# A change to a kernel

A Trainium2 kernel in Tile. Each change is traced through the code before it is run; then its result is given, and at the end why.

## The inputs

From the reference program:

~~~python
D_MODEL = 1024
BATCH = 1
SEQ = 512
DEPTH = 2
GRID_W = 64
CTX_LEN = 256
N_MIXERS = 3
FFN_HIDDEN = -(-8 * D_MODEL // (3 * 256)) * 256
CONV_WIDTH = 3
MLA_HEADS = D_MODEL // 64
MLA_Q_LORA = 3 * D_MODEL // 4
MLA_KV_LORA = D_MODEL // 4
MLA_NOPE = 64
MLA_ROPE = 32
MLA_V = 64
DIFF_HEADS = 8
DIFF_HEAD_DIM = D_MODEL // (2 * DIFF_HEADS)
ROPE_THETA = 10000.0
NORM_EPS = 1e-6
Q_BLOCK = 128
kernel_name = 'hybrid_conv_mla_diffattn_dit_trunk'
_drawn_inputs = setup_inputs
def setup_inputs(seed: int = 0) -> dict:
    key = jax.random.key(seed)
    ks = iter(jax.random.split(key, 40))
    def nrm(shape, scale):
        return jax.random.normal(next(ks), shape, jnp.float32) * scale
    def gain(shape):
        return 1.0 + 0.02 * jax.random.normal(next(ks), shape, jnp.float32)
    n_a, n_b, n_c = (len(range(k, DEPTH, N_MIXERS)) for k in range(N_MIXERS))
    d, f = D_MODEL, FFN_HIDDEN
    return {
        'x': nrm((BATCH, SEQ, d), 1.0),
        'c': nrm((BATCH, d), 1.0),
        'ctx': nrm((BATCH, CTX_LEN, d), 1.0),
        'c_ctx': nrm((d,), 1.0),
        'norm_mix_g': gain((DEPTH, d)),
        'norm_ffn_g': gain((DEPTH, d)),
        'mod_w': nrm((DEPTH, d, 6 * d), 0.5 * d ** -0.5),
        'mod_b': nrm((DEPTH, 6 * d), 0.02),
        'ffn_w_gate': nrm((DEPTH, d, f), d ** -0.5),
        'ffn_w_up': nrm((DEPTH, d, f), d ** -0.5),
        'ffn_w_down': nrm((DEPTH, f, d), f ** -0.5),
        'conv_w_in': nrm((n_a, d, 3 * d), d ** -0.5),
        'conv_k': nrm((n_a, CONV_WIDTH, d), CONV_WIDTH ** -0.5),
        'conv_b': nrm((n_a, d), 0.02),
        'conv_w_out': nrm((n_a, d, d), d ** -0.5),
        'mla_w_in': nrm((n_b, d, MLA_Q_LORA + MLA_KV_LORA + MLA_ROPE), d ** -0.5),
        'mla_q_norm_g': gain((n_b, MLA_Q_LORA)),
        'mla_w_q_up': nrm((n_b, MLA_Q_LORA, MLA_HEADS * (MLA_NOPE + MLA_ROPE)), MLA_Q_LORA ** -0.5),
        'mla_kv_norm_g': gain((n_b, MLA_KV_LORA)),
        'mla_w_kv_up': nrm((n_b, MLA_KV_LORA, MLA_HEADS * (MLA_NOPE + MLA_V)), MLA_KV_LORA ** -0.5),
        'mla_qn_nope_g': gain((n_b, MLA_NOPE)),
        'mla_qn_rope_g': gain((n_b, MLA_ROPE)),
        'mla_kn_nope_g': gain((n_b, MLA_NOPE)),
        'mla_kn_rope_g': gain((n_b, MLA_ROPE)),
        'mla_w_out': nrm((n_b, MLA_HEADS * MLA_V, d), (MLA_HEADS * MLA_V) ** -0.5),
        'diff_w_in': nrm((n_c, d, 3 * d), d ** -0.5),
        'diff_qn_g': gain((n_c, DIFF_HEAD_DIM)),
        'diff_kn_g': gain((n_c, DIFF_HEAD_DIM)),
        'diff_lq1': nrm((n_c, DIFF_HEAD_DIM), 0.1),
        'diff_lk1': nrm((n_c, DIFF_HEAD_DIM), 0.1),
        'diff_lq2': nrm((n_c, DIFF_HEAD_DIM), 0.1),
        'diff_lk2': nrm((n_c, DIFF_HEAD_DIM), 0.1),
        'diff_sub_g': gain((n_c, 2 * DIFF_HEAD_DIM)),
        'diff_w_out': nrm((n_c, d, d), d ** -0.5),
    }
def setup_inputs(seed=0):
    import zlib
    import numpy as np
    out = dict(_drawn_inputs(seed))
    spreads = {}
    factors = {'ctx': 6.031,
     'norm_mix_g': 4.44,
     'norm_ffn_g': 22.414,
     'conv_b': 40.728,
     'mla_q_norm_g': 42.394,
     'mla_kv_norm_g': 47.364,
     'mla_qn_nope_g': 48.391,
     'mla_qn_rope_g': 64.0,
     'mla_kn_nope_g': 60.196,
     'mla_kn_rope_g': 64.0}
    for name, (base, spread) in spreads.items():
        noise = np.random.default_rng([zlib.crc32(name.encode()), seed]).standard_normal(out[name].shape)
        drawn = base * np.exp(spread * noise) if base else spread * noise
        out[name] = jnp.asarray(drawn.astype(out[name].dtype))
    for name, factor in factors.items():
        out[name] = (out[name] * factor).astype(out[name].dtype)
    return out
~~~

## The kernel

This version passes the check below. Parts that the changes do not touch are left out, as marked.

~~~python
import math
from contextlib import ExitStack
import numpy as np
import concourse.bass as bass
import concourse.tile as tile
from concourse import mybir
from concourse.masks import make_identity
from concourse._compat import with_exitstack
F32 = mybir.dt.float32
F32R = mybir.dt.float32r
I32 = mybir.dt.int32
AF = mybir.ActivationFunctionType
ALU = mybir.AluOpType
AX = mybir.AxisListType
PSUM = bass.MemoryType.PSUM
P = 128
D = 1024
ND = D // P
TL, TC = 512, 256
T = TL + TC
LAT, CTX = slice(0, TL), slice(TL, T)
HA, HB = slice(0, TL // 2), slice(TL // 2, TL)
STREAMS = (CTX, LAT)
FF = 2816
NJ = FF // P
QL, KVL = 768, 256
NH, DN, DR, DV = 16, 64, 32, 64
DH = DN + DR
NT = T // P
NTL = TL // P
EPS = 1e-6
UMAX = 1024
URGENT = 200
GROUPS = [(0, 2), (2, 6), (6, 10), (10, 14), (14, 18), (18, 22)]
V_NMIX, V_NFFN, V_MODB, V_CK, V_CB, V_QG, V_KVG, V_CT = 0, 16, 32, 128, 152, 160, 166, 168
V_QN, V_KN = 184, 185
V_ALL = 186
R_QN, R_QR, R_KN, R_KR, R_C, R_CC = 0, 64, 96, 160, 192, 1216
R_ALL = 2240
def width(s):
    return s.stop - s.start
@with_exitstack
def tile_trunk(ctx, tc, hT, cols, rows, rope, mod0, modw, cin, cout, gu, dn0, dn1, dnt, kvin, qin,
               kvup, qup, wo3, wout, out):
    nc = tc.nc
    ctx.enter_context(tc.manual_schedule(engines={mybir.EngineType.PE, mybir.EngineType.SP}))
    base = ctx.enter_context(tc.tile_pool(name="base", bufs=1))
    hid = ctx.enter_context(tc.tile_pool(name="hid", bufs=1))
    ones = base.tile([P, 1], F32, name="ones")
    nc.gpsimd.memset(ones, 1.0 / D)
    ident = base.tile([P, P], F32, name="ident")
    make_identity(nc, ident)
    col = base.tile([P, V_ALL], F32, name="col")
    nc.sync.dma_start(out=col, in_=cols)
    h = base.tile([P, ND, TL], F32, name="h")
    M = base.tile([P, 2, 2, 6, ND], F32, name="M")
    G = base.tile([P, 2, 2, 2, ND], F32, name="G")
    rowb = base.tile([P, R_C], F32, name="rowb")
    nc.gpsimd.dma_start(out=rowb, in_=rows[0:R_C].partition_broadcast(P))
    rtab = base.tile([P, 2, 2, NTL, DR], F32, name="rtab")
    gq = base.tile([P, 1], F32, name="gq")
    nc.gpsimd.dma_start(out=rtab[:, 0], in_=rope)
    nc.gpsimd.tensor_scalar(out=gq, in0=col[:, V_QN:V_QN + 1], scalar1=DH ** -0.5, scalar2=None, op0=ALU.mult)
    nc.gpsimd.tensor_tensor(out=gq, in0=gq, in1=col[:, V_KN:V_KN + 1], op=ALU.mult)
    for i, off in ((1, R_KR), (0, R_QR)):
        g = rowb[:, off:off + DR]
        nc.gpsimd.tensor_tensor(out=rtab[:, i, 0], in0=rtab[:, 0, 0],
                                in1=g.unsqueeze(1).to_broadcast([P, NTL, DR]), op=ALU.mult)
        for b in range(2):
            nc.gpsimd.tensor_tensor(
                out=rtab[:, i, 1].rearrange("p t (a b e) -> p t a b e", a=2, b=2)[:, :, :, b],
                in0=rtab[:, 0, 1].rearrange("p t (a b e) -> p t a b e", a=2, b=2)[:, :, :, b],
                in1=g.rearrange("p (a b e) -> p a b e", a=2, b=2)[:, :, 1 - b].unsqueeze(1)
                .to_broadcast([P, NTL, 2, DR // 4]), op=ALU.mult)
    def vcol(off, n):
        return col[:, off:off + n]
    def modb(layer):
        return col[:, V_MODB + 48 * layer:V_MODB + 48 * layer + 48].rearrange("p (s j) -> p s j", s=6)
    nhalf = base.tile([P, 24], F32, name="nhalf")
    nc.gpsimd.memset(nhalf, -0.5)
    def rsqrt(y, x):
        shape = x.shape
        e = nhalf[:, :1]
        for _ in shape[2:]:
            e = e.unsqueeze(1)
        nc.gpsimd.tensor_tensor(out=y, in0=x, in1=e.to_broadcast(list(shape)), op=ALU.pow)
    def rsqrt_v(y, x, t):
        nc.vector.tensor_scalar(out=y.bitcast(I32), in0=x.bitcast(I32), scalar1=-0.5,
                                scalar2=float(0x5f3759df), op0=ALU.mult, op1=ALU.add)
        for _ in range(3):
            nc.vector.tensor_tensor(out=t, in0=y, in1=y, op=ALU.mult)
            nc.vector.scalar_tensor_tensor(out=t, in0=t, scalar=-0.5, in1=x, op0=ALU.mult, op1=ALU.mult)
            nc.vector.scalar_tensor_tensor(out=y, in0=t, scalar=1.5, in1=y, op0=ALU.add, op1=ALU.mult)
    def table(func, x):
        d = base.tile([P, 1], F32, tag="dummy", name="dummy")
        nc.scalar.activation(out=d, in_=x, func=func)
    def mm3(ps, pairs):
        n = len(pairs)
        for i, ((wh, wl), (xh, xl)) in enumerate(pairs):
            nc.tensor.matmul(ps, wh, xh, start=i == 0, stop=False)
            nc.tensor.matmul(ps, wh, xl, start=False, stop=False)
            nc.tensor.matmul(ps, wl, xh, start=False, stop=i == n - 1)
    class Weights:
        def __init__(self, raw, hl, umax=UMAX):
            self.raw, self.hl, self.todo, self.ready, self.ahead = raw, hl, [], [], 2
            self.eng = nc.vector
            self.umax = umax
        def add(self, ap, n):
            self.todo.append((ap, n))
        def _issue(self, eng=None):
            ap, n = self.todo.pop(0)
            r = self.raw.tile([P, self.umax], F32, tag="wr", name="wr")
            nc.sync.dma_start(out=r[:, :n], in_=ap)
            w = self.hl.tile([P, 2, self.umax], F32R, tag="wh", name="wh")
            nc.scalar.copy(out=w[:, 0, :n], in_=r[:, :n])
            (eng or self.eng).tensor_tensor(out=w[:, 1, :n], in0=r[:, :n], in1=w[:, 0, :n].bitcast(F32),
                                             op=ALU.subtract)
            self.ready.append(w)
        def fill(self):
            while len(self.ready) <= self.ahead and self.todo:
                self._issue()
        def get(self):
            self.fill()
            return self.ready.pop(0)
    def wtile(w, per, k, sl):
        b = k * per
        return w[:, 0, b + sl.start:b + sl.stop], w[:, 1, b + sl.start:b + sl.stop]
    M8 = slice(0, P)
    def mod_apply(layer, sub, stream):
        g = vcol((V_NMIX, V_NFFN)[sub] + 8 * layer, 8)
        nc.vector.scalar_tensor_tensor(out=G[:, layer, stream, sub], in0=M[:, layer, stream, 3 * sub + 1],
                                       scalar=1.0, in1=g, op0=ALU.add, op1=ALU.mult)
    class Norm:
        def __init__(self, layer, sub, hof, acc, tmp, ps):
            self.l, self.s, self.hof, self.acc, self.tmp, self.ps = layer, sub, hof, acc, tmp, ps
            self.x, self.r = {}, {}
        def sq(self, j, st):
            n = width(st)
            if j == 0:
                nc.scalar.activation(out=self.acc[:, st], in_=self.hof(j, st), func=AF.Square)
            else:
                t = self.tmp.tile([P, TL], F32, tag="sq", name="sq")
                nc.scalar.activation(out=t[:, :n], in_=self.hof(j, st), func=AF.Square)
                eng = nc.gpsimd if j < ND - 1 and (self.l or self.s or st is CTX) else nc.vector
                eng.tensor_tensor(out=self.acc[:, st], in0=self.acc[:, st], in1=t[:, :n], op=ALU.add)
        def ms(self, st):
            n = width(st) // P
            ms = self.ps.tile([P, TL], F32, tag="ps", name="ms")
            for t in range(n):
                nc.tensor.matmul(ms[:, t:t + 1], self.acc[:, st.start + t * P:st.start + (t + 1) * P], ones,
                                 start=True, stop=True)
            x = self.tmp.tile([P, 3, 4], F32, tag="rs", name="rs")
            nc.vector.tensor_scalar(out=x[:, 0, :n], in0=ms[:, :n], scalar1=EPS, scalar2=None, op0=ALU.add)
            rsqrt(x[:, 1, :n], x[:, 0, :n])
            self.x[st.start] = x
        def rb(self, st, keep=None):
            n = width(st)
            rb = self.ps.tile([P, TL], F32, tag="ps", name="rb")
            for t in range(n // P):
                nc.tensor.matmul(rb[:, t * P:(t + 1) * P],
                                 self.x[st.start][:, 1, t:t + 1].to_broadcast([P, P]), ident, start=True, stop=True)
            if keep is not None:
                nc.scalar.copy(out=keep[:, st], in_=rb[:, :n])
                self.r[st.start] = keep[:, st]
            else:
                self.r[st.start] = rb[:, :n]
        def apply(self, j, st, ah, al):
            n = width(st)
            s = 1 if st is CTX else 0
            rb = self.r[st.start]
            g = G[:, self.l, s, self.s, j:j + 1]
            sh = M[:, self.l, s, 3 * self.s, j:j + 1]
            u = self.tmp.tile([P, TL], F32, tag="u", name="u")
            nc.vector.scalar_tensor_tensor(out=u[:, :n], in0=self.hof(j, st), scalar=g, in1=rb,
                                           op0=ALU.mult, op1=ALU.mult)
            nc.scalar.activation(out=ah[:, j, st], in_=u[:, :n], func=AF.Identity, bias=sh)
            nc.vector.scalar_tensor_tensor(out=al[:, j, st], in0=u[:, :n], scalar=sh,
                                           in1=ah[:, j, st].bitcast(F32), op0=ALU.add, op1=ALU.subtract)
    def unit_mm(ps, w, ah, al, st):
        n = width(st)
        mm3(ps[:, :n], [(wtile(w, P, k, M8), (ah[:, k, st], al[:, k, st])) for k in range(ND)])
    def mm_k(ps, w, k, ah, al, st):
        wh, wl = wtile(w, P, k, M8)
        nc.tensor.matmul(ps, wh, ah[:, k, st], start=k == 0, stop=False)
        nc.tensor.matmul(ps, wh, al[:, k, st], start=False, stop=False)
        nc.tensor.matmul(ps, wl, ah[:, k, st], start=False, stop=k == ND - 1)
    def first_units(W, n, ah, al, pspool, norm, early):
        ws = [W.get() for _ in range(n)]
        full = [pspool.tile([P, TL], F32, tag="ps", name="pu") for _ in range(n)]
        res = [{LAT.start: p} for p in full]
        for e, st in enumerate(early):
            for i in range(n):
                if st is CTX:
                    res[i][CTX.start] = pspool.tile([P, TL], F32, tag="ps", name="pu")
# ... lines 195 to 205 left out
    def unit(W, ah, al, pspool, streams):
        w = W.get()
        res = {}
        for st in streams:
            res[st.start] = pspool.tile([P, TL], F32, tag="ps", name="pu")
            unit_mm(res[st.start], w, ah, al, st)
        return res
    class Down:
        def __init__(self, W, groups, pspool, streams, upd):
            self.W, self.groups, self.ps, self.streams, self.upd = W, groups, pspool, streams, upd
        def args(self, gi):
            K = self.groups[gi][1] - self.groups[gi][0]
            mper = 8 // K
            return K, mper, mper * P
        def mtile(self, w, m, st, chunks, K, mper, cols):
            ps = self.ps.tile([P, TL], F32, tag="ps", name="pd")
            n = width(st)
            lo = (m % mper) * P
            mm3(ps[:, :n], [(wtile(w, cols, k, slice(lo, lo + P)),
                             (chunks[k][:, 0, st], chunks[k][:, 1, st])) for k in range(K)])
            self.upd(m, st, ps[:, :n])
        def run(self, gi, chunks):
            K, mper, cols = self.args(gi)
            for u in range(8 // mper):
                w = self.W.get()
                for m in range(u * mper, (u + 1) * mper):
                    for st in self.streams:
                        self.mtile(w, m, st, chunks, K, mper, cols)
        def k_outer(self, gi, ws, chunks, st, ms):
            K, mper, cols = self.args(gi)
            n = width(st)
            part = [self.ps.tile([P, TL], F32, tag="ps", name="pk")[:, :n] for _ in ms]
# ... lines 238 to 280 left out
    def ffn(W, layer, ah, al, pspool, tmp, streams, upd, units, each, finish):
# ... lines 282 to 284 left out
        def elementwise(j, g, u):
            sg = tmp.tile([P, T], F32, tag="sg", name="sg")
            for st in streams:
                nc.scalar.activation(out=sg[:, st], in_=g[st.start][:, :width(st)], func=AF.Silu)
            for st in streams:
                nc.vector.tensor_tensor(out=sg[:, st], in0=sg[:, st], in1=u[st.start][:, :width(st)],
                                        op=ALU.mult)
            hc = hid.tile([P, 2, T], F32R, tag="hc", name="hc", bufs=6)
            nc.scalar.copy(out=hc[:, 0, full], in_=sg[:, full])
            nc.vector.tensor_tensor(out=hc[:, 1, full], in0=sg[:, full], in1=hc[:, 0, full].bitcast(F32),
                                    op=ALU.subtract)
            chunks[j] = hc
# ... lines 297 to 306 left out
    def ffn_units(W, layer, dn):
        gi = 0
        for j in range(NJ):
            W.add(gu[layer, j, 0], 1024)
            W.add(gu[layer, j, 1], 1024)
            if j == GROUPS[gi][1]:
                for u in range(4 if gi else 2):
                    W.add(dn[gi - 1, u] if gi else dnt[layer, u], 1024)
                gi += 1
        for u in range(4):
            W.add(dn[gi - 1, u], 1024)
    stA = ExitStack()
    stPA = ExitStack()
    psA = stPA.enter_context(tc.tile_pool(name="psA", bufs=8, space=PSUM))
    stE = ExitStack()
    early = stE.enter_context(tc.tile_pool(name="early", bufs=2, side="right"))
    wraw = stA.enter_context(tc.tile_pool(name="wrawA", bufs=3))
    whl = stA.enter_context(tc.tile_pool(name="whlA", bufs=4))
    tmp = stA.enter_context(tc.tile_pool(name="tmpA", bufs=2))
    one = stA.enter_context(tc.tile_pool(name="oneA", bufs=1))
    W = Weights(wraw, whl)
# ... lines 328 to 340 left out
    hctx = one.tile([P, ND, TC], F32, tag="hctx", name="hctx")
    acc = one.tile([P, T], F32, name="acc")
    def hof(j, st):
        return hctx[:, j, :] if st is CTX else h[:, j, st]
    cs = one.tile([P, ND, 2], F32, name="cs")
    nc.scalar.activation(out=cs, in_=vcol(V_CT, 16).rearrange("p (k c) -> p k c", c=2), func=AF.Silu)
    csp = one.tile([P, ND, 32], F32, name="csp")
    nc.gpsimd.memset(csp, 0.0)
    nc.gpsimd.tensor_copy(out=csp[:, :, :2], in_=cs)
    norm = Norm(0, 0, hof, acc, tmp, psA)
    for i in range(4):
        nc.sync.dma_start(out=hctx[:, 2 * i:2 * i + 2], in_=hT[:, 2 * i:2 * i + 2, CTX])
# ... lines 353 to 357 left out
    def mod0_load(q):
        for c in range(4):
            if q % 2 and c > 1:
                mw = early.tile([P, 2, 4, P], F32, tag="modr", name="mw")
            else:
                mw = hid.tile([P, 2, 4, P], F32, tag="hc", name="mw", bufs=6)
            nc.sync.dma_start(out=mw, in_=mod0[q, c])
            mws[q, c] = mw
    psm = {}
    def mod0_mm(q, cs_):
        if 0 in cs_:
            psm[q] = psA.tile([P, TL], F32, tag="ps", name="psm")
        for c in cs_:
            for k in range(2):
                for g in range(4):
                    nc.tensor.matmul(psm[q][32 * g:32 * g + 32, :P], csp[:, 2 * c + k], mws[q, c][:, k, g],
                                     start=c == 0 and k == 0, stop=c == 3 and k == 1, tile_position=(0, 32 * g))
    def mod0_apply(q):
        mrow = tmp.tile([P, P], F32, tag="mrow", name="mrow", bufs=1)
        nc.vector.tensor_copy(out=mrow, in_=psm[q][:, :P])
        psmt = psA.tile([P, TL], F32, tag="ps", name="psmt")
        nc.tensor.transpose(psmt[:, :P], mrow, ident)
        js = slice(2 * q, 2 * q + 2)
        view = psmt[:, :P].rearrange("p (s j r) -> p s j r", s=2, j=2)
        for st in range(2):
            nc.vector.tensor_tensor(out=M[:, 0, st, 0:2, js], in0=view[:, :, :, st], in1=modb(0)[:, 0:2, js],
                                    op=ALU.add)
            nc.vector.scalar_tensor_tensor(out=G[:, 0, st, 0, js], in0=M[:, 0, st, 1, js], scalar=1.0,
                                           in1=vcol(V_NMIX, 8)[:, js], op0=ALU.add, op1=ALU.mult)
    rkeep = tmp.tile([P, T], F32, tag="sg", name="rkeep")
    ah = one.tile([P, ND, T], F32R, tag="a0", name="ah")
    al = one.tile([P, ND, T], F32R, tag="a1", name="al")
# ... lines 390 to 404 left out
    pu = [{st.start: psA.tile([P, TL], F32, tag="ps", name="pu") for st in STREAMS} for _ in range(3)]
    def apply_q(q):
        for j in (2 * q, 2 * q + 1):
            for st in STREAMS:
                norm.apply(j, st, ah, al)
    def conv_k(k):
        for i in range(3):
            for st in STREAMS:
                mm_k(pu[i][st.start][:, :width(st)], ws3[i], k, ah, al, st)
    def mod0_q(q):
        mod0_mm(q, range(4))
        mod0_apply(q)
        apply_q(q)
# ... lines 418 to 431 left out
    cb = early.tile([P, 2, D], F32, name="cb", bufs=1)
    nc.sync.dma_start(out=cb, in_=rows[R_C:R_C + 2 * D].partition_broadcast(P).rearrange("p (s d) -> p s d", s=2))
    nc.scalar.activation(out=cb, in_=cb, func=AF.Silu)
    modlist = [(0, s, j, 2) for s in (2, 3, 4, 5) for j in range(ND)]
    modlist += [(1, s, j, 2) for s in (0, 1) for j in range(ND)]
    modlist += [(1, s, j, 1) for s in (2, 3, 4, 5) for j in range(ND)]
    mod_at = [0]
    junk = early.tile([P, D], F32, name="junk", bufs=1)
    def mod_step(n):
        for _ in range(n):
            if mod_at[0] >= len(modlist):
                return
            l, s, j, ns = modlist[mod_at[0]]
            r = early.tile([P, D], F32, tag="modr", name="modr")
            nc.sync.dma_start(out=r, in_=modw[mod_at[0]])
            for st in range(ns):
                nc.vector.tensor_tensor_reduce(out=junk, in0=r, in1=cb[:, st], scale=1.0, scalar=0.0,
                                               op0=ALU.mult, op1=ALU.add,
                                               accum_out=M[:, l, st, s, j:j + 1])
            mod_at[0] += 1
            if j == ND - 1:
                for st in range(ns):
                    nc.vector.tensor_tensor(out=M[:, l, st, s], in0=M[:, l, st, s], in1=modb(l)[:, s],
                                            op=ALU.add)
                    if s in (1, 4):
                        mod_apply(l, s // 3, st)
    ck = vcol(V_CK, 24).rearrange("p (w j) -> p w j", w=3)
    zts = [one.tile([P, T + 4], F32, tag=f"z{i}", name=f"z{i}") for i in range(2)]
# ... lines 460 to 462 left out
    def conv_elementwise(j, c, u, b):
        z = zts[j % 2]
        cS = tmp.tile([P, T], F32, tag="sg", name="cS")
        y = early.tile([P, T + 2], F32, tag="y", name="y", bufs=1)
# ... lines 467 to 471 left out
        n = T + 2
        nc.scalar.activation(out=y, in_=z[:, 0:n], func=AF.Identity, scale=ck[:, 0, j:j + 1],
                             bias=vcol(V_CB, 8)[:, j:j + 1])
        nc.vector.scalar_tensor_tensor(out=y, in0=z[:, 1:n + 1], scalar=ck[:, 1, j:j + 1], in1=y,
# ... lines 476 to 478 left out
        gS = tmp.tile([P, T], F32, tag="sg", name="gS")
# ... lines 480 to 483 left out
        hc = hid.tile([P, 2, T], F32R, tag="hc", name="hc", bufs=6)
# ... lines 485 to 487 left out
    def updater(layer, s):
        def upd(m, st, ps):
            n = width(st)
            i = 1 if st is CTX else 0
            nc.vector.scalar_tensor_tensor(out=hof(m, st), in0=ps, scalar=M[:, layer, i, s, m:m + 1],
                                           in1=hof(m, st), op0=ALU.mult, op1=ALU.add)
        return upd
    chunks = []
    norm = Norm(0, 1, hof, acc, tmp, psA)
    down = Down(W, [(0, 4), (4, 8)], psA, STREAMS, updater(0, 2))
    for j in range(ND):
        trio = [units.pop(0) if units else unit(W, ah, al, psA, STREAMS) for _ in range(3)]
        chunks.append(conv_elementwise(j, *trio))
        mod_step((5,5,5,5,4,4,4,0)[j])
# ... lines 502 to 504 left out
    ah = one.tile([P, ND, T], F32R, tag="a0", name="ah")
    al = one.tile([P, ND, T], F32R, tag="a1", name="al")
    down.last_two(1, chunks, norm, ah, al)
    units = first_units(W, 3, ah, al, psA, norm, (CTX, HA))
    norm = Norm(1, 0, hof, acc, tmp, psA)
    nxt = []
    def finish(down, gi, chunks):
        nxt.append(one.tile([P, ND, T], F32R, tag="a0", name="ah"))
        nxt.append(one.tile([P, ND, T], F32R, tag="a1", name="al"))
        down.last_two(gi, chunks, norm, *nxt)
    ffn(W, 0, ah, al, psA, tmp, STREAMS, updater(0, 5), units, lambda j: mod_step((0,0,3)[min(j, 2)]), finish)
    ah, al = nxt
    stE.close()
    op = ctx.enter_context(tc.tile_pool(name="op", bufs=1, side="right"))
    o = op.tile([P, ND, TL], F32, name="o")
    def tok(t):
        return slice(t * P, (t + 1) * P)
    def mm3_tok(ps, w, per, k0, ks, t, first, last, xh, xl, sl):
        for k in ks:
            wh, wl = wtile(w, per, k - k0, sl)
            nc.tensor.matmul(ps, xh(k, t), wh, start=k == first, stop=False)
            nc.tensor.matmul(ps, xl(k, t), wh, start=False, stop=False)
            nc.tensor.matmul(ps, xh(k, t), wl, start=False, stop=k == last)
    def a_h(k, t):
        return ah[:, k, tok(t)]
    def a_l(k, t):
        return al[:, k, tok(t)]
    NKV = KVL + DR
    kvraw = one.tile([P, NT, NKV], F32, tag="hctx", name="kvraw")
    kst = base.tile([P, 3, NT, 2], F32, name="kst")
# ... lines 535 to 537 left out
    def kv_evac(t):
        nc.scalar.copy(out=kvraw[:, t], in_=kps[t][:, :NKV])
        sqt = tmp.tile([P, TL], F32, tag="sq", name="sqt")
        nc.scalar.activation(out=sqt[:, :KVL], in_=kps[t][:, :KVL], func=AF.Square, scale=KVL ** -0.5,
                             accum_out=kst[:, 0, t, 0:1])
        nc.scalar.activation(out=sqt[:, KVL:NKV], in_=kps[t][:, KVL:NKV], func=AF.Square, scale=DR ** -0.5,
                             accum_out=kst[:, 0, t, 1:2])
    def kv_proj(ts_):
        for t in ts_:
            kps[t] = psA.tile([P, TL], F32, tag="ps", name="kps")
        for u in range(4):
            for t in ts_:
                mm3_tok(kps[t][:, :NKV], kws[u], NKV, 2 * u, (2 * u, 2 * u + 1), t, 0, ND - 1, a_h, a_l, allkv)
        for t in ts_:
            kv_evac(t)
# ... lines 553 to 561 left out
    kvn = [hid.tile([P, 2, T], F32R, tag="hc", name="hc", bufs=6) for _ in range(2)]
    kpe = base.tile([P, NT, DR], F32, name="kpe")
    def halves(x):
        return x.rearrange("p t (a b e) -> p t a b e", a=2, b=2)
    def kv_norm(ts_):
# ... lines 567 to 576 left out
        if n == 2:
            nc.gpsimd.tensor_tensor(out=kpe[:, sl], in0=pe,
                                    in1=rowb[:, R_KR:R_KR + DR].unsqueeze(1).to_broadcast([P, n, DR]), op=ALU.mult)
        else:
            tt = tmp.tile([P, 4, DR], F32, tag="rt", name="rt")
            for b in range(2):
                nc.gpsimd.tensor_tensor(out=halves(tt)[:, :, :, b], in0=halves(pe)[:, :, :, 1 - b],
                                        in1=halves(rtab[:, 1, 1])[:, :, :, b], op=ALU.mult)
            nc.gpsimd.tensor_tensor(out=kpe[:, sl], in0=pe, in1=rtab[:, 1, 0], op=ALU.mult)
            nc.gpsimd.tensor_tensor(out=kpe[:, sl], in0=kpe[:, sl], in1=tt, op=ALU.add)
        for c in range(2):
            pt = psA.tile([P, TL], F32, tag="ps", name="pt")
# ... lines 589 to 591 left out
            cols_ = slice(ts_[0] * P, ts_[1] * P)
            nc.scalar.activation(out=kvn[c][:, 0, cols_], in_=pt[:, :n * P], func=AF.Identity, scale=g)
            nc.vector.scalar_tensor_tensor(out=kvn[c][:, 1, cols_], in0=pt[:, :n * P], scalar=g,
                                           in1=kvn[c][:, 0, cols_].bitcast(F32), op0=ALU.mult, op1=ALU.subtract)
    qraw = [o.rearrange("p a t -> p (a t)")[:, t * QL:(t + 1) * QL] for t in range(4)]
    qst = base.tile([P, 3, 4, 4], F32, name="qst")
    for blk in range(3):
        qw = [W.get() for _ in range(2)]
        for t in range(4):
            ps = psA.tile([P, TL], F32, tag="ps", name="qps")
# ... lines 602 to 605 left out
            sqt = tmp.tile([P, TL], F32, tag="sq", name="sqt")
            nc.scalar.activation(out=sqt[:, :256], in_=ps[:, :256], func=AF.Square, scale=QL ** -0.5,
                                 accum_out=qst[:, 0, t, blk:blk + 1])
            if blk == 2:
                q0 = qst[:, 0, t]
                nc.vector.tensor_tensor(out=q0[:, 3:4], in0=q0[:, 0:1], in1=q0[:, 1:2], op=ALU.add)
                nc.vector.scalar_tensor_tensor(out=q0[:, 3:4], in0=q0[:, 2:3], scalar=EPS, in1=q0[:, 3:4],
                                               op0=ALU.add, op1=ALU.add)
                rsqrt(qst[:, 1, t, 0:1], q0[:, 3:4])
                nc.vector.tensor_scalar(out=qraw[t], in0=qraw[t], scalar1=qst[:, 1, t, 0:1], scalar2=None,
                                        op0=ALU.mult)
        if blk == 0:
            kv_norm((4, 6))
            kv_norm((0, 4))
    qns = [hid.tile([P, 2, T], F32R, tag="hc", name="hc", bufs=6).rearrange("p a b -> p (a b)")
# ... lines 621 to 623 left out
    def q_norm():
        for c in range(6):
            pt = psA.tile([P, TL], F32, tag="ps", name="pt")
            for t in range(4):
                nc.tensor.transpose(pt[:, tok(t)], qraw[t][:, c * P:(c + 1) * P], ident)
            g = vcol(V_QG, 6)[:, c:c + 1]
            nc.scalar.activation(out=qn_h[c], in_=pt, func=AF.Identity, scale=g)
            nc.vector.scalar_tensor_tensor(out=qn_l[c], in0=pt, scalar=g, in1=qn_h[c].bitcast(F32),
                                           op0=ALU.mult, op1=ALU.subtract)
    table(AF.Exp, qst[:, 1, 3, 0:1])
    stA.close()
    stB = ExitStack()
    def pool(st, name, bufs=1, **kw):
        return st.enter_context(tc.tile_pool(name=name, bufs=bufs, reuse_waits="tile", **kw))
    wrawB = pool(stB, "wrawB", 1)
    whlB = pool(stB, "whlB", 1)
    bE = pool(stB, "bE", 1)
    bL = pool(stB, "bL", 2)
    bgq = []
    def bg(n):
        for _ in range(min(n, len(bgq))):
            bgq.pop(0)[1]()
    def flush(tag):
        while any(t == tag for t, _ in bgq):
            bg(1)
    def defer(tag, f, *args, **kw):
        bgq.append((tag, lambda: f(*args, **kw)))
    wdma, wsplit = {}, {}
    boot = [True]
    def side():
        return nc.vector if boot[0] else nc.gpsimd
    def rsqrt_s(x):
        if boot[0]:
            rsqrt_v(x[:, 1], x[:, 0], x[:, 2])
        else:
            rsqrt(x[:, 1], x[:, 0])
    def w_dma(key, ap, n, bufs):
        r = wrawB.tile([P, n], F32, tag=f"r{n}", name="wrb", bufs=bufs)
        nc.sync.dma_start(out=r, in_=ap)
        wdma[key] = r
    def w_split(key, n, bufs):
        r = wdma.pop(key)
        w = whlB.tile([P, 2, n], F32R, tag=f"w{n}", name="whb", bufs=bufs)
        nc.scalar.copy(out=w[:, 0], in_=r)
        nc.vector.tensor_tensor(out=w[:, 1], in0=r, in1=w[:, 0].bitcast(F32), op=ALU.subtract)
        wsplit[key] = w
    def kv_load(p):
        return [lambda: w_dma(("kv", p), kvup[p], 512, 1), lambda: w_split(("kv", p), 512, 2)]
    def q_load(g, u):
        return [lambda: w_dma(("q", g, u), qup[3 * g + u], 768, 2), lambda: w_split(("q", g, u), 768, 3)]
    for f in kv_load(0) + q_load(0, 0) + q_load(0, 1) + q_load(0, 2) + kv_load(1):
        f()
    kcats = [bE.tile([P, NT, 2, DN], F32, name=f"kcat{i}") for i in range(2)]
    khs = [bL.tile([P, 2, T], F32R, name=f"kh{i}", bufs=1) for i in range(2)]
# ... lines 678 to 680 left out
    def bcast(x, shape):
        return x.unsqueeze(len(shape) - 1).to_broadcast(shape)
    def kv_pieces(p):
        w = {}
        def piece(t):
            if t == 0:
                w[0] = wsplit.pop(("kv", p))
                vt[p] = bL.tile([P, NT, 2, P], F32R, tag="v", name="v", bufs=3)
                w[1] = bE.tile([P, NT, 2, DN], F32, tag="ksq", name="ksq")
            ps = getp()
            for e in range(2):
                out_ = ps[:, 256 * e:256 * e + 256]
                tt = tok(t + e)
                for c in range(2):
                    wh, wl = wtile(w[0], 256, c, slice(0, 256))
                    nc.tensor.matmul(out_, kvn[c][:, 0, tt], wh, start=c == 0, stop=False)
                    nc.tensor.matmul(out_, kvn[c][:, 1, tt], wh, start=False, stop=False)
                    nc.tensor.matmul(out_, kvn[c][:, 0, tt], wl, start=False, stop=c == 1)
            v4 = ps.rearrange("p (t e s d) -> p t e s d", t=2, e=2, s=2)
            vv = vt[p][:, t:t + 2]
            nc.scalar.copy(out=vv[:, :, :, :DV], in_=v4[:, :, :, 1])
            nc.scalar.activation(out=w[1][:, t:t + 2], in_=v4[:, :, :, 0], func=AF.Square, scale=DN ** -0.5)
            nc.scalar.copy(out=kcats[p % 2][:, t:t + 2], in_=v4[:, :, :, 0])
            nc.vector.tensor_tensor(out=vv[:, :, :, DV:], in0=v4[:, :, :, 1], in1=vv[:, :, :, :DV].bitcast(F32),
                                    op=ALU.subtract)
        def fin():
            tag = ("kv", p)
            x = bE.tile([P, 3, NT, 2], F32, tag="kx", name="kx", bufs=2)
            kc = kcats[p % 2]
            defer(tag, nc.vector.tensor_reduce, out=x[:, 0], in_=w[1], axis=AX.X, op=ALU.add)
            defer(tag, side().tensor_scalar, out=x[:, 0], in0=x[:, 0], scalar1=EPS, scalar2=1.0, op0=ALU.add,
                  op1=ALU.mult)
            defer(tag, rsqrt_s, x)
            defer(tag, side().tensor_tensor, out=kc, in0=kc, in1=bcast(x[:, 1], [P, NT, 2, DN]), op=ALU.mult)
        return [lambda t=t: piece(t) for t in range(0, NT, 2)] + [fin]
    def q_pieces(g):
        w = {}
        def piece(t, u):
            if t == 0 and u == 0:
                qcat[g] = bE.tile([P, NTL, 4, DH], F32, tag="qcat", name="qcat", bufs=2)
                w[1] = bE.tile([P, 3, 2, NTL, 4], F32, tag="qx", name="qx", bufs=2)
# ... lines 722 to 732 left out
            sq = bE.tile([P, 4, DH], F32, tag="qsq", name="qsq", bufs=2)
# ... lines 734 to 738 left out
        def fin(t0):
            x = w[1][:, :, :, t0:t0 + 2]
            defer(("q", g), side().tensor_scalar, out=x[:, 0], in0=x[:, 0], scalar1=EPS, scalar2=1.0,
                  op0=ALU.add, op1=ALU.mult)
            defer(("q", g), rsqrt_s, x)
            for t in (t0, t0 + 1):
                scale(t)
        def scale(t):
# ... lines 747 to 752 left out
            def rot():
                nc.gpsimd.tensor_tensor(out=qp, in0=qp, in1=bcast(y[:, 1], [P, 4, DR]), op=ALU.mult)
                tt = bE.tile([P, 4, DR], F32, tag="rt", name="rt", bufs=2)
                for b in range(2):
                    nc.gpsimd.tensor_tensor(
                        out=halves(tt)[:, :, :, b], in0=halves(qp)[:, :, :, 1 - b],
                        in1=rtab[:, 0, 1, t].rearrange("p (a b e) -> p a b e", a=2, b=2)[:, :, b].unsqueeze(1)
                        .to_broadcast([P, 4, 2, 8]), op=ALU.mult)
                nc.gpsimd.tensor_tensor(out=qp, in0=qp,
                                        in1=rtab[:, 0, 0, t].unsqueeze(1).to_broadcast([P, 4, DR]), op=ALU.mult)
                nc.gpsimd.tensor_tensor(out=qp, in0=qp, in1=tt, op=ALU.add)
            defer(("q", g), rot)
        return [[lambda t=t, u=u: piece(t, u) for u in range(3)] for t in range(NTL)], \
            [lambda: fin(0), lambda: fin(2)]
    def k_evac(pt, t0, t1, dst):
        n = (t1 - t0) * P
        sl = slice(t0 * P, t1 * P)
        rows_ = slice(0, dst.shape[0])
        nc.scalar.copy(out=dst[:, 0, sl], in_=pt[rows_, :n])
        nc.vector.tensor_tensor(out=dst[:, 1, sl], in0=pt[rows_, :n], in1=dst[:, 0, sl].bitcast(F32),
                                op=ALU.subtract)
    def qk_pieces(hd):
        def qpiece():
            flush(("q", hd // 4))
            kq[hd] = (khs[hd % 2], bL.tile([P, 2, TL], F32R, tag="qh", name="qh"))
            pt = getp()
            for t in range(NTL):
                nc.tensor.transpose(pt[:DH, tok(t)], qcat[hd // 4][:, t, hd % 4], ident)
            dst = kq[hd][1]
            nc.scalar.activation(out=dst[:DH, 0], in_=pt[:DH], func=AF.Copy, scale=gq[:DH])
            nc.vector.scalar_tensor_tensor(out=dst[:DH, 1], in0=pt[:DH], scalar=gq[:DH], in1=dst[:DH, 0].bitcast(F32),
                                           op0=ALU.mult, op1=ALU.subtract)
        def kpiece(t0, t1):
            flush(("kv", hd // 2))
            pt = getp()
            for t in range(t0, t1):
                nc.tensor.transpose(pt[:DN, tok(t - t0)], kcats[(hd // 2) % 2][:, t, hd % 2], ident)
            k_evac(pt, t0, t1, khs[hd % 2][:DN])
        return [qpiece, lambda: kpiece(0, 4), lambda: kpiece(4, 6)]
    psP = [psA, "ps"]
    def getp():
        return psP[0].tile([P, TL], F32, tag=psP[1], name="pp")
    kvp = {p: kv_pieces(p) for p in range(8)}
    qp_ = {g: q_pieces(g) for g in range(4)}
    qkp = {hd: qk_pieces(hd) for hd in range(NH)}
    def boot_run(fs):
        for f in fs:
            f()
            bg(99)
    for t0, t1 in ((0, 4), (4, 6)):
        pt = getp()
        for t in range(t0, t1):
            nc.tensor.transpose(pt[:DR, tok(t - t0)], kpe[:, t], ident)
        for kh in khs:
            k_evac(pt, t0, t1, kh[DN:DH])
    boot_run(kvp[0])
    q_norm()
    stPA.close()
    psS = pool(stB, "psS", 2, space=PSUM)
    psP[:] = [pool(stB, "psP", 4, space=PSUM), "pp"]
    for i in range(2):
        boot_run(qp_[0][0][2 * i] + qp_[0][0][2 * i + 1] + [qp_[0][1][i]])
    for u in range(3):
        boot_run(q_load(1, u))
    boot_run(kvp[1])
    boot_run(qp_[1][0][0])
    boot_run(qkp[0])
    agenda = {}
    def plan(i, slot, f):
        agenda.setdefault((max(i, 0), slot), []).append(f)
    for p in range(2, 8):
# ... lines 824 to 826 left out
        for t in range(3):
            plan(8 * p - 12 + 2 * t, "A", kvp[p][t])
        plan(8 * p - 8, "C", kvp[p][3])
    for g in range(1, 4):
        i0 = 16 * g - 24
        for u in range(3):
            if g > 1:
                ld = q_load(g, u)
                plan(i0 - 3 + u, "L", ld[0])
                plan(i0 - 2 + u, "E", ld[1])
            for t in range(NTL):
                if g > 1 or t > 2:
                    plan(i0 + 4 * t + (1, 2, 2 if t % 2 == 0 else 3)[u], "A", qp_[g][0][t][u])
        for f in range(2):
            if g > 1 or f > 0:
                plan(i0 + 7 + 8 * f, "C", qp_[g][1][f])
    for hd in range(1, NH):
        for i in range(3):
# ... lines 845 to 849 left out
    NI = NH * 4
    AHEAD = 2
    def s_mm(i):
        hd, t = divmod(i, 4)
        kh, qh = kq[hd]
        ps = psS.tile([P, 2 * TL], F32, tag="s", name="s")
        for sl in (LAT, CTX):
            nc.tensor.matmul(ps[:, sl], qh[:DH, 0, tok(t)], kh[:DH, 0, sl], start=True, stop=False)
            nc.tensor.matmul(ps[:, sl], qh[:DH, 1, tok(t)], kh[:DH, 0, sl], start=False, stop=False)
            nc.tensor.matmul(ps[:, sl], qh[:DH, 0, tok(t)], kh[:DH, 1, sl], start=False, stop=True)
        x = bL.tile([P, 4], F32, tag="sx", name="sx", bufs=4)
        pr = bL.tile([P, T], F32, tag="pr", name="pr", bufs=3)
        nc.vector.tensor_reduce(out=x[:, 0:1], in_=ps[:, :T], axis=AX.X, op=ALU.max, negate=True)
        live[i] = (ps, x, pr)
    def s_exp(i):
        ps, x, pr = live[i]
        nc.scalar.activation(out=pr, in_=ps[:, :T], func=AF.Exp, bias=x[:, 0:1], accum_out=x[:, 1:2])
    def s_norm(i):
        ps, x, pr = live[i]
        nc.vector.reciprocal(out=x[:, 2:3], in_=x[:, 1:2])
        nc.gpsimd.tensor_scalar(out=pr, in0=pr, scalar1=x[:, 2:3], scalar2=1.0, op0=ALU.mult, op1=ALU.mult)
    def t_hi(i, b):
        pr = live[i][2]
        if i % 2 == 0 and b == 0:
            live["pt", i // 2] = bL.tile([P, 2, NT, 2 * P], F32R, tag="pt", name="pt")
        pt = live["pt", i // 2]
        q = slice((i % 2) * P, (i % 2 + 1) * P)
        ps = getp()[:, :3 * P].rearrange("p (e q) -> p e q", e=3)
        for e in range(3):
            nc.tensor.transpose(ps[:, e], pr[:, tok(3 * b + e)], ident)
        nc.scalar.copy(out=pt[:, 0, 3 * b:3 * b + 3, q], in_=ps)
        return lambda: nc.vector.tensor_tensor(out=pt[:, 1, 3 * b:3 * b + 3, q], in0=ps,
                                               in1=pt[:, 0, 3 * b:3 * b + 3, q].bitcast(F32), op=ALU.subtract)
    def pv_step(pair):
# ... lines 884 to 893 left out
        t2 = bL.tile([P, 2 * P], F32, tag="ot", name="ot", bufs=1)
# ... lines 895 to 898 left out
    def run_slot(i, s):
        for f in agenda.pop((i, s), []):
            f()
    for i in range(AHEAD):
        s_mm(i)
        s_exp(i)
        s_norm(i)
    boot_run(qp_[1][0][1] + [qp_[1][1][0]] + qp_[1][0][2])
    boot[0] = False
    stM = ExitStack()
    stM.enter_context(tc.manual_schedule(engines={mybir.EngineType.DVE}))
    for i in range(NI + 2):
        j = i + AHEAD
# ... lines 912 to 930 left out
        bg(4)
    stM.close()
    stB.close()
    stC = ExitStack()
    actC = pool(stC, "actC", 1)
    ahC = actC.tile([P, ND, TL], F32R, name="ahC")
    alC = actC.tile([P, ND, TL], F32R, name="alC")
    tmpC = pool(stC, "tmpC", 2)
    wrawC = pool(stC, "wrawC", 3)
    whlC = pool(stC, "whlC", 4)
    oneC = pool(stC, "oneC", 1)
    psC = pool(stC, "psC", 8, space=PSUM)
    WC = Weights(wrawC, whlC)
    WC.add(wo3[3], 768)
    for m in range(3, ND):
        WC.add(wout[m - 3], 1024)
    ffn_units(WC, 1, dn1)
    table(AF.Silu, live[NI - 1][1][:, 2:3])
    accC = oneC.tile([P, T], F32, name="accC")
    oc = []
    for c in range(ND):
        if c < 6:
            oc.append(hid.tile([P, 2, T], F32R, tag="hc", name="hc", bufs=6)[:, :, :TL])
        else:
            oc.append(oneC.tile([P, 2, TL], F32R, name=f"oc{c}"))
# ... lines 956 to 959 left out
    def wo_w(m, k):
        if m >= 3:
            return wtile(ws[m], P, k, M8)
        if k < 6:
            return wtile(wsplit["wo", m], P, k, M8)
        return wtile(wtail, P, 2 * m + k - 6, M8)
    def wo_mm(ps, m, ks, st):
        for k in ks:
            wh, wl = wo_w(m, k)
            nc.tensor.matmul(ps, wh, oc[k][:, 0, st], start=k == 0, stop=False)
            nc.tensor.matmul(ps, wh, oc[k][:, 1, st], start=False, stop=False)
            nc.tensor.matmul(ps, wl, oc[k][:, 0, st], start=False, stop=k == ND - 1)
    wtail = WC.get()
    ws = {3: WC.get()}
    pss = [psC.tile([P, TL], F32, tag="ps", name="pw") for _ in range(4)]
# ... lines 975 to 982 left out
    for st in (HA, HB):
        for i in range(4):
            ps = psC.tile([P, TL], F32, tag="ps", name="pw")
# ... lines 986 to 995 left out
    def done(m):
        nc.sync.dma_start(out=out[m], in_=h[:, m])
# ... lines 998 to 1000 left out
def layout(x, c, ctx, c_ctx, norm_mix_g, norm_ffn_g, mod_w, mod_b, ffn_w_gate, ffn_w_up, ffn_w_down,
           conv_w_in, conv_k, conv_b, conv_w_out, mla_w_in, mla_q_norm_g, mla_w_q_up, mla_kv_norm_g,
           mla_w_kv_up, mla_qn_nope_g, mla_qn_rope_g, mla_kn_nope_g, mla_kn_rope_g, mla_w_out, **_):
    def cc(a):
        return np.ascontiguousarray(a)
    def percol(a):
        a = np.asarray(a)
        n = a.shape[-1] // P
        return a.reshape(-1, n, P).transpose(2, 0, 1).reshape(P, -1)
    def gain(g):
        r = np.ones((P, 1), np.float32)
        r[:DN, 0] = g[0]
        return r
    def coltiles(w, m):
        K, N = w.shape
        return w.reshape(K // P, P, N // m, m).transpose(2, 1, 0, 3)
    def down_units(w, k, m):
        K, N = w.shape
        t = w.reshape(K // (k * P), k, P, N // m, m)
        return t.transpose(0, 3, 2, 1, 4).reshape(K // (k * P), N // m, P, k * m)
# ... lines 1021 to 1061 left out
_INS = ["hT", "cols", "rows", "rope", "mod0", "modw", "cin", "cout", "gu", "dn0", "dn1", "dnt", "kvin", "qin",
        "kvup", "qup", "wo3", "wout"]
def kernel(**inputs):
# ... lines 1065 to 1069 left out
    for name in _INS:
        arrays[f"in_{name}"] = data[name]
        args.append(nc.dram_tensor(f"in_{name}", data[name].shape, F32, kind="ExternalInput").ap())
    args.append(nc.dram_tensor("out_0", (ND, P, TL), F32, kind="ExternalOutput").ap())
# ... lines 1074 to 1079 left out
~~~

## The check

Each version is built for the chip and then run in the instruction-level simulator with its race detector on. The run must end, and the outputs must be finite and agree with the reference within bounds. A version can fail by a data race, a semaphore race, a deadlock, NaN or inf, wrong values, a read of memory that it has not written, or a refusal by the build. The simulator fills memory that was never written with NaN and refuses most reads of bytes that still belong to an earlier tile. Tile gives a tile its slot at its first write; tiles of one tag take their slots in the order in which the code first writes them, while other ready work may be reordered; a deadlock over slots is found when the kernel is built.

## Change 1, to the kernel above

~~~diff
--- before.py
+++ after.py
@@ -344,7 +344,7 @@
         return hctx[:, j, :] if st is CTX else h[:, j, st]
     cs = one.tile([P, ND, 2], F32, name="cs")
     nc.scalar.activation(out=cs, in_=vcol(V_CT, 16).rearrange("p (k c) -> p k c", c=2), func=AF.Silu)
-    csp = one.tile([P, ND, 32], F32, name="csp")
+    csp = early.tile([P, T + 2], F32, tag="y", name="csp", bufs=1)[:, :ND * 32].rearrange("p (k c) -> p k c", c=32)
     nc.gpsimd.memset(csp, 0.0)
     nc.gpsimd.tensor_copy(out=csp[:, :, :2], in_=cs)
     norm = Norm(0, 0, hof, acc, tmp, psA)
@@ -373,7 +373,7 @@
                     nc.tensor.matmul(psm[q][32 * g:32 * g + 32, :P], csp[:, 2 * c + k], mws[q, c][:, k, g],
                                      start=c == 0 and k == 0, stop=c == 3 and k == 1, tile_position=(0, 32 * g))
     def mod0_apply(q):
-        mrow = tmp.tile([P, P], F32, tag="mrow", name="mrow", bufs=1)
+        mrow = early.tile([P, D], F32, tag="junk", name="mrow", bufs=1)[:, :P]
         nc.vector.tensor_copy(out=mrow, in_=psm[q][:, :P])
         psmt = psA.tile([P, TL], F32, tag="ps", name="psmt")
         nc.tensor.transpose(psmt[:, :P], mrow, ident)
@@ -436,7 +436,7 @@
     modlist += [(1, s, j, 2) for s in (0, 1) for j in range(ND)]
     modlist += [(1, s, j, 1) for s in (2, 3, 4, 5) for j in range(ND)]
     mod_at = [0]
-    junk = early.tile([P, D], F32, name="junk", bufs=1)
+    junk = early.tile([P, D], F32, tag="junk", name="junk", bufs=1)
     def mod_step(n):
         for _ in range(n):
             if mod_at[0] >= len(modlist):
@@ -517,6 +517,7 @@
     stE.close()
     op = ctx.enter_context(tc.tile_pool(name="op", bufs=1, side="right"))
     o = op.tile([P, ND, TL], F32, name="o")
+    wkv = ctx.enter_context(tc.tile_pool(name="wkv", bufs=1, side="right", reuse_waits="tile"))
     def tok(t):
         return slice(t * P, (t + 1) * P)
     def mm3_tok(ps, w, per, k0, ks, t, first, last, xh, xl, sl):
@@ -578,7 +579,7 @@
             nc.gpsimd.tensor_tensor(out=kpe[:, sl], in0=pe,
                                     in1=rowb[:, R_KR:R_KR + DR].unsqueeze(1).to_broadcast([P, n, DR]), op=ALU.mult)
         else:
-            tt = tmp.tile([P, 4, DR], F32, tag="rt", name="rt")
+            tt = tmp.tile([P, TL], F32, tag="u", name="u")[:, :NTL * DR].rearrange("p (t d) -> p t d", d=DR)
             for b in range(2):
                 nc.gpsimd.tensor_tensor(out=halves(tt)[:, :, :, b], in0=halves(pe)[:, :, :, 1 - b],
                                         in1=halves(rtab[:, 1, 1])[:, :, :, b], op=ALU.mult)
@@ -630,7 +631,6 @@
             nc.scalar.activation(out=qn_h[c], in_=pt, func=AF.Identity, scale=g)
             nc.vector.scalar_tensor_tensor(out=qn_l[c], in0=pt, scalar=g, in1=qn_h[c].bitcast(F32),
                                            op0=ALU.mult, op1=ALU.subtract)
-    table(AF.Exp, qst[:, 1, 3, 0:1])
     stA.close()
     stB = ExitStack()
     def pool(st, name, bufs=1, **kw):
@@ -658,12 +658,12 @@
         else:
             rsqrt(x[:, 1], x[:, 0])
     def w_dma(key, ap, n, bufs):
-        r = wrawB.tile([P, n], F32, tag=f"r{n}", name="wrb", bufs=bufs)
+        r = (wkv if n == 512 else wrawB).tile([P, n], F32, tag=f"r{n}", name="wrb", bufs=bufs)
         nc.sync.dma_start(out=r, in_=ap)
         wdma[key] = r
     def w_split(key, n, bufs):
         r = wdma.pop(key)
-        w = whlB.tile([P, 2, n], F32R, tag=f"w{n}", name="whb", bufs=bufs)
+        w = (wkv if n == 512 else whlB).tile([P, 2, n], F32R, tag=f"w{n}", name="whb", bufs=bufs)
         nc.scalar.copy(out=w[:, 0], in_=r)
         nc.vector.tensor_tensor(out=w[:, 1], in0=r, in1=w[:, 0].bitcast(F32), op=ALU.subtract)
         wsplit[key] = w
@@ -799,23 +799,29 @@
         for f in fs:
             f()
             bg(99)
+    for f in kvp[0][:3]:
+        f()
+    q_norm()
+    stPA.close()
+    psS = pool(stB, "psS", 2, space=PSUM)
+    psP[:] = [pool(stB, "psP", 4, space=PSUM), "pp"]
+    for t in (0, 1):
+        boot_run(qp_[0][0][t])
+    boot_run([qp_[0][1][0], kvp[0][3]])
     for t0, t1 in ((0, 4), (4, 6)):
         pt = getp()
         for t in range(t0, t1):
             nc.tensor.transpose(pt[:DR, tok(t - t0)], kpe[:, t], ident)
         for kh in khs:
             k_evac(pt, t0, t1, kh[DN:DH])
-    boot_run(kvp[0])
-    q_norm()
-    stPA.close()
-    psS = pool(stB, "psS", 2, space=PSUM)
-    psP[:] = [pool(stB, "psP", 4, space=PSUM), "pp"]
-    for i in range(2):
-        boot_run(qp_[0][0][2 * i] + qp_[0][0][2 * i + 1] + [qp_[0][1][i]])
+    for t in (2, 3):
+        boot_run(qp_[0][0][t])
+    boot_run([qp_[0][1][1]])
+    table(AF.Exp, gq)
     for u in range(3):
         boot_run(q_load(1, u))
     boot_run(kvp[1])
-    boot_run(qp_[1][0][0])
+    boot_run(qp_[1][0][0] + qp_[1][0][1])
     boot_run(qkp[0])
     agenda = {}
     def plan(i, slot, f):
@@ -835,10 +841,10 @@
                 plan(i0 - 3 + u, "L", ld[0])
                 plan(i0 - 2 + u, "E", ld[1])
             for t in range(NTL):
-                if g > 1 or t > 2:
+                if g > 1:
                     plan(i0 + 4 * t + (1, 2, 2 if t % 2 == 0 else 3)[u], "A", qp_[g][0][t][u])
         for f in range(2):
-            if g > 1 or f > 0:
+            if g > 1:
                 plan(i0 + 7 + 8 * f, "C", qp_[g][1][f])
     for hd in range(1, NH):
         for i in range(3):
@@ -903,7 +909,7 @@
         s_mm(i)
         s_exp(i)
         s_norm(i)
-    boot_run(qp_[1][0][1] + [qp_[1][1][0]] + qp_[1][0][2])
+    boot_run([qp_[1][1][0]] + qp_[1][0][2] + qp_[1][0][3] + [qp_[1][1][1]])
     boot[0] = False
     stM = ExitStack()
     stM.enter_context(tc.manual_schedule(engines={mybir.EngineType.DVE}))
~~~

### Trace

1. Hunks in order.
- H1: `csp` becomes a 256-column view of an `early` tile, tag "y", `bufs=1`, [P,770].
- H2: `mrow` becomes a 128-column view of an `early` tile, tag "junk", `bufs=1`.
- H3: `junk` names tag "junk" explicitly and shares that slot.
- H4: new right-side pool `wkv`, opened after `op`.
- H5: `tt` in `kv_norm` moves from tag "rt" to a view of `tmp` tag "u".
- H6: the `table(AF.Exp, qst...)` call before `stA.close()` goes.
- H7, H8: tags "r512" and "w512" move from `wrawB`/`whlB` to `wkv`.
- H9: boot order changes. `kvp[0][:3]` runs first, its `fin` later. The `kpe` transposes move to `psP`. `table(AF.Exp, gq)` is added and `qp_[1][0][1]` moves earlier.
- H10: the agenda drops all g=1 entries.
- H11: the boot tail runs those g=1 entries.

2. H1. Does `csp` block the first `y`? `csp` is written by `nc.gpsimd.memset(csp, 0.0)` over the 256 viewed columns, then by the copy into `[:, :, :2]`. Its only printed reader is the matmul in `mod0_mm` on `csp[:, 2 * c + k]`, index 0..7, 32 contiguous columns each, all inside the memset region. The `mod0_q` calls (lines 418 to 431) are left out but precede the conv loop, where `y` is first written. The matmuls need `csp` and `mws`, nothing from `y`, so the slot passes on without a cycle.

3. H2, H3. Four `mrow` tiles (q=0..3) then `junk` use one 4096-byte slot. Each `mrow` is fully written by `tensor_copy(out=mrow, in_=psm[q][:, :P])` and read by the transpose; both cover columns 0..127. `junk` is first written in `mod_step`, called in the conv loop after the last `mod0_apply`. The last `mrow` is released by its transpose, which depends on nothing in `mod_step`.

4. H5. `NTL * DR` = 128 of 512 columns, viewed [P,4,32] as before. b=0 and b=1 together write every element before `in1=tt`. Tag "u" has two slots; earlier `u` tiles from `Norm.apply` are read by `activation(out=ah...)` and the `al` write, which the projections feeding `kv_norm` already need. GpSimd works on SBUF, on the same partitions.

5. H4, space. `wkv` holds r512: 512×4 = 2048 bytes, and w512: 2×512×4×2 = 8192 bytes, 10240 in total. It opens while the stA pools are live. On the right side, before `stE.close()`, `early` holds modr 2×4096, `cb` 8192, junk 4096, y 3080: 23560 bytes plus padding. After it, `op` 16384 + `wkv` 10240 = 26624. The old version held `csp` 1024, `mrow` 512 and "rt" 2×512 on the left: 2560 bytes now freed. Old peak: left + 23560. New second phase: left − 2560 + 26624 = left + 24064, about 500 bytes above, or 484 if y pads to 3104 less 4. Correction: padding 3080 to 32 bytes gives 3104, early 23584, excess 480 bytes.

6. Is 480 bytes available? Left side from printed lines, old version. `hid` 6×6144 = 36864. `wraw` 12288, `whl` 32768. `one`: a0, a1 49152, hctx max(8192, 6×288×4 = 6912) = 8192, acc 3072, z 2×3088 = 6176, cs 64, csp 1024: 67680. `tmp`: sq 4096, u 4096, sg 6144, rs ~128, mrow 512, rt 1024: 16000. `base`: h 16384, ident 512, col 744, M 768, G 256, rowb 768, rtab 2048, kpe 768, kst 144, qst 192, small ~250: ~22830. Sum ≈ 188430. New: 188430 − 2560 + 26624 ≈ 212500. The Trainium skill, "SBUF — State Buffer", gives about 208 KiB usable, about 212800 bytes: a margin near 300 bytes. Left-out lines may allocate more, so the total cannot be closed exactly; printed lines fit.

7. Phase C. `ctx` keeps `wkv` alive to the end. `base` 22830 + `hid` 36864 + right 26624 + `actC` 32768 + `wrawC` 12288 + `whlC` 32768 + `oneC` 11264 + `tmpC` ~15000 ≈ 190400, well under the limit; `wsplit["wo", m]` comes from left-out lines. Phase B keeps its total, since the 10240 bytes only change pool.

8. H7/H8. `wkv` sits on bytes of the closed `early`; `r` is fully written by its DMA and `w[:, 0]`, `w[:, 1]` by the split before any read. r512 has one slot: kv1's DMA follows kv0's split in code. w512 holds kv0 and kv1 in two slots. Only the waits on `stA`'s tiles drop, which Tile replaces with waits on `early`'s tiles.

9. H9, deferred `fin` for p=0. `w[1]` (tag "ksq", one slot) is written by the three pieces and read by the reduce in `kvp[0][3]`, run through `boot_run`, so `bg(99)` traces it at once. The next "ksq" tile comes in `boot_run(kvp[1])`, later. `kcats[0]` is scaled before `boot_run(qkp[0])` reads it. `fin` touches no PSUM, so running after `stPA.close()` is legal.

10. `kpe` transposes. `getp()` now gives "pp" tiles of `psP`, four banks, beside `psS` 2×2 banks: eight. Each `pt` is read by two `k_evac` calls directly after, rows 0..31 into `kh[64:96]`. `kpe` lives in `base`, written in `kv_norm`. Both `khs` rope rows are written before the first `s_mm`.

11. q weights, tag "w768", three slots. g=0: t=0,1, fin(0), t=2,3, fin(2), all before `q_load(1, u)`, so the g=1 splits follow the last g=0 readers on PE. g=1: t=0,1 before `qkp[0]`; fin(0), t=2, t=3, fin(2) in the boot tail: each piece once, each `fin` after its two t. Lines 722 to 732 and 734 to 738 of `piece` are left out.

12. H10. g=2: i0 = 8, DMAs at 5,6,7, splits at 6,7,8. Previously g=1, t=3 ran at −8+12+(1,2,3) = 5,6,7; now it finishes earlier, freeing w768 sooner. "qcat" has two slots: g=2 is first written at i=9+, taking g=0's slot; this plan is unchanged. fin(2) of g=1 now runs with `boot[0]` true, through `rsqrt_v` with `x[:, 2]` as scratch, the same shape as fin(0); `rsqrt_v` writes `t` before reading it.

13. H6 and the new `table`. `gq` is written at the start in `base`; the output is a "dummy" tile with no printed reader. Its removed wait on `qst` ordered only that dummy. Table placement affects time alone.

14. No printed line yields an unwritten read, a slot cycle or a skipped piece. The riskiest new item is `wkv` beside the stA pools: about 212500 of about 212800 bytes, made to fit by the `csp`, `mrow` and `tt` lines of H1, H2 and H5. A refusal for space stays possible through unseen allocations; a slot deadlock under the manual PE order ranks below it. The forecast is a pass.

Verdict before the run: it passes the check (chance of passing: 72 in 100).

### Result

The version produced NaN or inf.

~~~text
NonfiniteError: dt.float32@gq_78_set:[[1, 128], [1, 1]]_acted has 64 nonfinite elements, 50%
~~~

## Trying a fix

The message names the Exp activation of `gq`: 64 of 128 elements nonfinite. `table` computes `func(x)` itself into `dummy`, so its operand must keep Exp finite. `gq` is the query gain times the key gain times `DH ** -0.5`. `gain` in `layout` puts real gains on the first `DN` = 64 rows and ones on the rest. `setup_inputs` scales those gains by 48.391 and 60.196, so these rows hold near 2913 / 9.8 = 297; fp32 exp overflows above about 88.7. The other 64 rows hold 0.102. The added `table(AF.Exp, gq)` set this off. One repair is a written, bounded operand that outlives `stA`. `qst[:, 1, 3, 0:1]`, the former operand, is in `base` and passed this Exp; the new placement stays. The Silu call reads a softmax reciprocal, which is safe.

~~~diff
--- before.py
+++ after.py
@@ -818,5 +818,5 @@
         boot_run(qp_[0][0][t])
     boot_run([qp_[0][1][1]])
-    table(AF.Exp, gq)
+    table(AF.Exp, qst[:, 1, 3, 0:1])
     for u in range(3):
         boot_run(q_load(1, u))
~~~

The operand is the reciprocal root mean square of a token's query row, written by `rsqrt` before `stA.close()`, and its Exp was finite in the passing kernel. `qst` stays allocated in `base`, so the later read meets no reused bytes and adds no space. The build already accepted the tight pools. The remaining risk is a fault in the reordered boot or in `wkv` reuse that the early stop hid; a pass is likely. Chance of passing: 88 in 100.

The patched version passed the check.

The pass confirms that the new Exp operand cleared the error and that no fault behind it stopped the run; the patched version was not run on a chip. It cures the overflow, adds no extra order beyond the former wait on `qst`, and gives up only the `gq` operand, keeping the later placement. That `gain` fills the two columns behind `gq` was a guess at left-out lines, stated as fact.

## Why change 1 failed

The rule that decides the case comes from the message: a nonfinite activation result stops the run, whether or not anything reads it. Before the change, the Exp load ran on a reciprocal root mean square, which kept the unread result finite.

Only the check is known to object, as no printed line reads the "dummy" tile. The Trainium skill, "ScalarE: Activation LUTs", speaks of clamping out-of-range inputs, so a chip may not produce the simulator's inf.

The trace in hindsight. Step 13 stood on the faulty line and closed it: "`gq` is written at the start in `base`; the output is a "dummy" tile with no printed reader", then "Table placement affects time alone." It checked that the operand was written and that the result was unread. It assumed that an unread result cannot fail the check, and it never evaluated Exp on the new operand, which had changed from a reciprocal root to a product of gains.

Step 14 inherited the error, ranking space as the riskiest item and forecasting a pass. The sums of steps 6 and 7 recount correctly (about 212500 and 190400 bytes), and the version did build. The run of the patched version, with the same pools and boot order, showed no second fault.

To carry over. When a change gives an activation a new operand, compute that operand's magnitude from the input factors and see that the function stays finite there, even if nothing reads the result. For Exp in fp32, the value after scale and bias must stay below about 88.7.
